# A change to a kernel

A Trainium2 kernel in raw Bass. Each change is traced through the code before it is run; then its result is given, and at the end why.

## The inputs

From the reference program:

~~~python
D_MODEL = 1024
BATCH = 1
SEQ = 512
DEPTH = 2
N_A = DEPTH // 2
N_B = DEPTH - N_A
HEAD_DIM = 64
MEM_LEN = 256
N_MEM_HEADS = 4
MEM_WIDTH = N_MEM_HEADS * HEAD_DIM
MIX_WIDTH = D_MODEL - MEM_WIDTH
CONV_CH = MIX_WIDTH
CONV_WIDTH = 31
N_FOX_HEADS = MIX_WIDTH // HEAD_DIM
D_FF = 2816
FFN_CONV_WIDTH = 3
BLOCK_Q = 128
RMS_EPS = 1e-6
LN_EPS = 1e-5
ROPE_THETA = 10000.0
N_SB_HEADS = D_MODEL // (2 * HEAD_DIM)
N_DSA_HEADS = D_MODEL // (2 * HEAD_DIM)
N_IDX_HEADS = 4
IDX_DIM = 64
DSA_TOPK_MAX = 256
N_DIFF_HEADS = D_MODEL // (2 * HEAD_DIM)
DIFF_DIM = HEAD_DIM
D_FF_2 = ((-(-8 * D_MODEL // 3)) + 255) // 256 * 256
SB_W = N_SB_HEADS * HEAD_DIM
DSA_W = N_DSA_HEADS * HEAD_DIM
EVEN_SPLITS = (SB_W, SB_W, SB_W, DSA_W, HEAD_DIM, HEAD_DIM, N_IDX_HEADS * IDX_DIM, IDX_DIM, N_IDX_HEADS)
EVEN_IN = sum(EVEN_SPLITS)
EVEN_OUT = SB_W + DSA_W
DIFF_W = N_DIFF_HEADS * 2 * DIFF_DIM
N_EVEN = (DEPTH + 1) // 2
N_ODD = DEPTH // 2
ALPHA = (2 * DEPTH) ** 0.25
def setup_inputs(seed=0):
    out = dict(first_inputs(seed))
    for name, value in second_inputs(seed + 1).items():
        if name != "x":
            out[name + "_2"] = value
    return out
def setup_inputs(seed=0):
    import zlib
    import numpy as np
    out = dict(_drawn_inputs(seed))
    spreads = {}
    factors = {'b_glu': 3.468,
     'ln_b': 3.742,
     'g_kv': 2.741,
     'g_mem': 8.0,
     'b_mod_2': 4.014,
     'lam_q1_2': 6.522,
     'lam_k1_2': 5.073,
     'lam_q2_2': 4.9,
     'lam_k2_2': 8.0,
     'subln_g_2': 22.841,
     'b_dw_f': 3.641}
    for name, (base, spread) in spreads.items():
        noise = np.random.default_rng([zlib.crc32(name.encode()), seed]).standard_normal(out[name].shape)
        drawn = base * np.exp(spread * noise) if base else spread * noise
        out[name] = jnp.asarray(drawn.astype(out[name].dtype))
    for name, factor in factors.items():
        out[name] = (out[name] * factor).astype(out[name].dtype)
    return out
~~~

## The kernel

This version passes the check below. Parts that the changes do not touch are left out, as marked.

~~~python
import itertools
import math
from contextlib import ExitStack
import concourse.bass as bass
from concourse import mybir
F32 = mybir.dt.float32
F32R = mybir.dt.float32r
I32 = mybir.dt.int32
ACT = mybir.ActivationFunctionType
ALU = mybir.AluOpType
AX = mybir.AxisListType
P = 128
D = 1024
KD = D // P
SEQ = 512
QT = SEQ // P
MEM = 256
DH = 64
# ... lines 19 to 25 left out
RING = 6
# ... lines 27 to 33 left out
SCALE = DH ** -0.5
# ... lines 35 to 42 left out
MOD_STRIP = 1024
MOD_PARTS = 12
# ... lines 45 to 49 left out
def build(nc, a, out):
    ctx = ExitStack()
    with ctx:
# ... lines 53 to 64 left out
        before = sb("before", [P, P])
        beforeR = sb("beforeR", [P, P], F32R)
        neg_tri = sb("neg_tri", [P, P])
        neg_ones = sb("neg_ones", [P, P])
# ... lines 69 to 124 left out
        with ExitStack() as side:
            keep = sb("keep", [P, 2, 1280], F32, side)
            stick_w = sb("stick_w", [P, 2, 1280], F32, side)
# ... lines 128 to 161 left out
        with ExitStack() as main:
            stQ = sb("stQ", [P, 4, SEQ], F32, main)
            spQ = sb("spQ", [P, 4, SEQ], F32, main)
            stK = sb("stK", [P, 4, SEQ], F32, main)
            ixQ = sb("ixQ", [P, 2, SEQ], F32, main)
            sb("even_end", [P, 2, SEQ], F32, main)
            stV = sb("stV", [P, QT, 512], F32, main)
# ... lines 169 to 186 left out
        def at(t, k, lo=0, hi=SEQ):
            return t[:, k, lo:hi] if isinstance(k, int) else t[:, bass.ds(k, 1), lo:hi].rearrange("p a n -> p (a n)")
        def span(t, lo, n):
            return t[:, :, lo:lo + n] if isinstance(lo, int) else t[:, :, bass.ds(lo, n)]
        class Signal:
            made = []
            def __init__(self, name, engine):
# ... lines 194 to 196 left out
                Signal.made.append(self)
            def reserve(self, n):
                first = self.count
                self.count += n
                return first
# ... lines 202 to 212 left out
        bank_read = [Signal("bank_read%d" % b, "pool") for b in range(RING)]
# ... lines 214 to 221 left out
        stick_z, stick_sum, stick_pv = Signal("stick_z", "pe"), Signal("stick_sum", "pe"), Signal("stick_pv", "pe")
# ... lines 223 to 234 left out
        stick_keep, stick_wt, relus = Signal("stick_keep", "act"), Signal("stick_wt", "act"), Signal("relus", "act")
# ... lines 236 to 242 left out
        stick_suffix, scored = Signal("stick_suffix", "dve"), Signal("scored", "dve")
# ... lines 244 to 255 left out
        class Strip:
            made = []
            landed = [0, 0]
            def __init__(self, form, kt, pieces, width, tokens, gain):
                self.n, self.slot, self.part = len(Strip.made), len(Strip.made) % 2, len(Strip.made) % SLOTS
                Strip.made.append(self)
# ... lines 262 to 264 left out
                wide = -(-tokens // (2 * P)) if form == "B" else -(-width // P)
                self.tiles = [Tile(self, f) for f in range(wide)]
                self.size = kt * width
            def load(self, sp):
                to = raw[:, self.slot, 0:self.size].rearrange("p (k c) -> p k c", k=self.kt)
                sp.wait_ge(weights_low.sem, START + self.n - 1)
                for lo, hi, src in self.pieces:
                    sp.dma_start(to[:, :, lo:hi], src).then_inc(raw_landed[self.slot], 16)
        class Tile:
            made = []
            ring = itertools.cycle(range(RING))
            def __init__(self, strip, f):
# ... lines 277 to 279 left out
                Tile.made.append(self)
                self.done = tile_done.reserve(1) + 1
                self.free = bank_read[self.bank].reserve(1)
                self.read = self.free + 1
            def groups(self):
                st = self.strip
                if st.form == "A":
                    def operands(wp, hp, k, lo=self.f * P):
                        return wp[:, st.part, k * st.width + lo:k * st.width + lo + P], hp[:, k, 0:st.tokens]
                    yield ps[:, self.bank, 0:st.tokens], operands
                else:
                    for j in range(2):
                        def operands(wp, hp, k, lo=(2 * self.f + j) * P):
                            return hp[:, k, lo:lo + P], wp[:, st.part, k * st.width:k * st.width + st.width]
                        yield ps[:, self.bank, j * st.width:j * st.width + st.width], operands
        def split_high(act, n):
# ... lines 296 to 301 left out
            if st.gain is None:
                last = act.activation(wH[:, st.part, 0:st.size], raw[:, st.slot, 0:st.size], ACT.Copy)
            else:
                for k in range(st.kt):
                    part = slice(k * st.width, k * st.width + st.width)
                    last = act.activation(wH[:, st.part, part], raw[:, st.slot, part], ACT.Copy, scale=col(st.gain[0], st.gain[1] + k))
            last.then_inc(weights_high.sem, 1)
        def split_low(dve, n):
# ... lines 310 to 313 left out
            if st.gain is None:
                last = dve.tensor_tensor(wL[:, st.part, 0:st.size], raw[:, st.slot, 0:st.size], wH[:, st.part, 0:st.size].bitcast(F32),
                                         ALU.subtract)
            else:
                for k in range(st.kt):
                    part = slice(k * st.width, k * st.width + st.width)
                    last = dve.scalar_tensor_tensor(wL[:, st.part, part], raw[:, st.slot, part], col(st.gain[0], st.gain[1] + k),
                                                    wH[:, st.part, part].bitcast(F32), ALU.mult, ALU.subtract)
            last.then_inc(weights_low.sem, 1)
        class Run:
            def __init__(self, form, count, kt, pieces, take, width=STRIP, tokens=SEQ, gain=None, order=None):
                self.form, self.kt, self.take = form, kt, take
                self.strips = [Strip(form, kt, pieces(s), width, tokens, gain(s) if gain else None) for s in range(count)]
                for s, st in enumerate(self.strips):
# ... lines 328 to 331 left out
            def tile_steps(self, pe, tile, srcH, srcL):
                n, last_group = tile.strip.n, None
                pe.wait_ge(bank_read[tile.bank].sem, tile.free)
                pe.wait_ge(weights_high.sem, START + n + 1)
                groups = list(tile.groups())
                for dst, operands in groups:
                    for t, (wp, hp) in enumerate(((wH, srcH), (wH, srcL), (wL, srcH))):
# ... lines 339 to 346 left out
            def multiply_gated(self, pe, pair, srcH, srcL, gate):
# ... lines 348 to 360 left out
                for i, k in enumerate(order[:together]):
                    gate.high(pe, k)
                    for tile in tiles:
                        if i == 0:
                            pe.wait_ge(bank_read[tile.bank].sem, tile.free)
# ... lines 366 to 375 left out
                for n, tile in enumerate(tiles):
# ... lines 377 to 409 left out
        def columns(w, lo, n, k0=0, kt=KD):
            return span(w.rearrange("(k p) c -> p k c", p=P)[:, k0:k0 + kt, :], lo, n)
        def plain(w, lo=0, k0=0, kt=KD):
            return lambda s: [(0, STRIP, columns(w, s * STRIP + lo, STRIP, k0, kt))]
# ... lines 414 to 425 left out
        class Take:
# ... lines 427 to 429 left out
            def numbered(self):
                return enumerate(self.run.strips)
# ... lines 432 to 453 left out
            def ready(self, pe, tile):
                pe.wait_ge(bank_read[tile.bank].sem, tile.read)
        class TakeCopy(Take):
            def __init__(self, dst, scale=1.0):
                self.dst, self.scale = dst, scale
            def scalar_take(self, act, s, st):
                tile = st.tiles[0]
                act.wait_ge(tile_done.sem, tile.done)
                act.activation(self.dst[:, 2 * s, :], ps[:, tile.bank, :], ACT.Copy, scale=self.scale).then_inc(bank_read[tile.bank].sem, 1)
            def vector_take(self, dve, s, st):
                tile = st.tiles[1]
                dve.wait_ge(tile_done.sem, tile.done)
                dve.tensor_scalar(self.dst[:, 2 * s + 1, :], ps[:, tile.bank, :], self.scale, None, ALU.mult).then_inc(bank_read[tile.bank].sem, 1)
        class TakeByScalar(Take):
            def __init__(self, dst, n=SEQ, first=0, scale=1.0):
                self.dst, self.n, self.first, self.scale = dst, n, first, scale
            def scalar_tile(self, act, tile):
                act.wait_ge(tile_done.sem, tile.done)
                act.activation(self.dst[:, self.first + tile.f, 0:self.n], ps[:, tile.bank, 0:self.n], ACT.Copy, scale=self.scale
                               ).then_inc(bank_read[tile.bank].sem, 1)
        class TakeScaled(Take):
            def __init__(self, dst, scale=lambda s: 1.0):
                self.dst, self.scale = dst, scale
            def vector_tile(self, dve, tile):
                dve.wait_ge(tile_done.sem, tile.done)
                dve.scalar_tensor_tensor(self.dst(tile.strip.s, tile.f), ps[:, tile.bank, :], self.scale(tile.strip.s), rstd[:, :], ALU.mult, ALU.mult
                                         ).then_inc(bank_read[tile.bank].sem, 1)
        class TakeValues(Take):
            def __init__(self, dst):
                self.dst = dst
            def halves(self, tile):
                w, s = tile.strip.width, tile.strip.s
                return (self.dst[:, 2 * tile.f:2 * tile.f + 2, s * w:s * w + w],
                        ps[:, tile.bank, 0:2 * w].rearrange("p (t c) -> p t c", t=2))
            def scalar_tile(self, act, tile):
                if tile.f == 0:
                    to, values = self.halves(tile)
                    act.wait_ge(tile_done.sem, tile.done)
                    act.activation(to, values, ACT.Copy).then_inc(bank_read[tile.bank].sem, 1)
            def vector_tile(self, dve, tile):
                if tile.f == 1:
                    to, values = self.halves(tile)
                    dve.wait_ge(tile_done.sem, tile.done)
                    dve.tensor_copy(to, values).then_inc(bank_read[tile.bank].sem, 1)
        class TakeScaledValues(Take):
            def __init__(self, dst, root):
                self.dst, self.root = dst, root
            def scalar_tile(self, act, tile):
# ... lines 502 to 508 left out
                last.then_inc(bank_read[tile.bank].sem, 1)
        class TakeMemV(Take):
            def __init__(self, layer):
                self.layer = layer
            def scalar_take(self, act, s, st):
                tile = st.tiles[0]
                act.wait_ge(tile_done.sem, tile.done)
                act.activation(memV[:, 2 * self.layer:2 * self.layer + 2, :], ps[:, tile.bank, 0:2 * MEM].rearrange("p (t c) -> p t c", t=2),
                               ACT.Copy).then_inc(bank_read[tile.bank].sem, 1)
        class TakeRope(Take):
# ... lines 519 to 535 left out
            def vector_tile(self, dve, tile):
# ... lines 537 to 539 left out
                dve.scalar_tensor_tensor(to, ps[:, tile.bank, :], scale, cosT[:, :], ALU.mult, ALU.mult
                                         ).then_inc(bank_read[tile.bank].sem, 1)
# ... lines 542 to 544 left out
            def ready(self, pe, tile):
                pe.wait_ge(rotated.sem, self.turned0 + self.number(tile) + 1)
        class TakeSparse(TakeRope):
# ... lines 548 to 554 left out
            def scalar_tile(self, act, tile):
                if (tile.strip.s, tile.f) in self.ROPED:
                    super().scalar_tile(act, tile)
                else:
                    act.wait_ge(tile_done.sem, tile.done)
                    act.activation(angle[:, 0, :], ps[:, tile.bank, :], ACT.Copy).then_inc(bank_read[tile.bank].sem, 1)
# ... lines 561 to 572 left out
        class TakeResidual(Take):
# ... lines 574 to 583 left out
            def scalar_take(self, act, s, st):
# ... lines 585 to 590 left out
                for tile in st.tiles:
                    k, x = 2 * s + tile.f, xT[:, 2 * s + tile.f, :]
                    act.wait_ge(bank_read[tile.bank].sem, tile.read)
# ... lines 594 to 598 left out
            def vector_take(self, dve, s, st):
                for tile in st.tiles:
                    t, x = ps[:, tile.bank, :], xT[:, 2 * s + tile.f, :]
                    dve.wait_ge(tile_done.sem, tile.done)
                    if self.gain is None:
                        dve.tensor_tensor(x, t, x, ALU.add).then_inc(bank_read[tile.bank].sem, 1)
                    else:
                        g = self.gain + 2 * s + tile.f
                        dve.scalar_tensor_tensor(x, t, mod_plus[:, g:g + 1], x, ALU.mult, ALU.add).then_inc(bank_read[tile.bank].sem, 1)
# ... lines 608 to 642 left out
        class TakeGlu(Take):
# ... lines 644 to 652 left out
            def vector_take(self, dve, s, st):
                value, gate_in = st.tiles
                dve.wait_ge(gates.sem, self.gate0 + s + 1)
                dve.sem_inc(bank_read[gate_in.bank].sem, 1)
                dve.scalar_tensor_tensor(conv_v[:, s, :], ps[:, value.bank, :], col("b_glu", s),
                                         tmpA[:, s % 2, :], ALU.add, ALU.mult).then_inc(bank_read[value.bank].sem, 1)
                dve.drain().then_inc(glu_done.sem, 1)
        class TakeForget(Take):
# ... lines 661 to 663 left out
            def scalar_tile(self, act, tile):
                act.wait_ge(bank_read[tile.bank].sem, tile.read)
# ... lines 666 to 669 left out
                act.activation(tmpA[0:FOX, 0, :], tmpA[0:FOX, 0, :], ACT.Exp, scale=-1.0)
                act.drain()
                act.activation(tmpA[0:FOX, 1, :], tmpA[0:FOX, 0, :], ACT.Ln, bias=1.0).then_inc(gates.sem, 1)
            def vector_tile(self, dve, tile):
                dve.wait_ge(tile_done.sem, tile.done)
                dve.tensor_tensor(gate[0:FOX, :], ps[0:FOX, tile.bank, :], rstd[0:FOX, :], ALU.mult
                                  ).then_inc(bank_read[tile.bank].sem, 1)
# ... lines 677 to 683 left out
        class TakeFF(Take):
# ... lines 685 to 725 left out
            def vector(self, dve):
# ... lines 727 to 729 left out
                for s in range(self.count + 1):
                    u, v = s % 2, (s - 1) % 2
                    if s < self.count:
# ... lines 733 to 735 left out
                        for tile in st.tiles:
                            dve.wait_ge(tile_done.sem, tile.done)
                            last = dve.tensor_tensor(ff_up[:, 2 * u + tile.f, :], ps[:, tile.bank, :], rstd[:, :], ALU.mult)
                            last.then_inc(bank_read[tile.bank].sem, 1)
# ... lines 740 to 764 left out
            def vector_plain(self, dve):
                for s, st in self.numbered():
# ... lines 767 to 770 left out
                    dve.sem_inc(bank_read[gate_in.bank].sem, 1)
                    dve.tensor_tensor(ff_tmp[:, s % 2, :], ps[:, value.bank, :], tmpB[:, s % 2, :], ALU.mult).then_inc(ff_prod.sem, 1)
                    dve.drain().then_inc(bank_read[value.bank].sem, 1)
# ... lines 774 to 829 left out
        class NormParts(Parts):
# ... lines 831 to 841 left out
            def tensor(self, pe):
# ... lines 843 to 848 left out
                if self.bname:
                    for tile in last:
                        pe.wait_ge(bank_read[tile.bank].sem, tile.read)
# ... lines 852 to 932 left out
        class Stage:
            apart = True
            def __init__(self):
                stages.append(self)
# ... lines 937 to 942 left out
        class Products(Stage):
            def __init__(self, prepare, *made, source=None, apart=False):
                super().__init__()
                self.prepare, self.runs, self.apart = prepare, made, apart
# ... lines 947 to 949 left out
            def tensor(self, pe):
                self.prepare.tensor(pe)
                for n, run in enumerate(self.runs):
                    run.multiply(pe, self.sourceH, self.sourceL, self.prepare.gate if n == 0 else None)
            def scalar(self, act):
                self.prepare.scalar(act)
                for run in self.runs:
                    run.take.scalar(act)
            def vector(self, dve):
                self.prepare.vector(dve)
                for run in self.runs:
                    run.take.vector(dve)
        class FeedForward(Stage):
            apart = False
            def __init__(self, prepare, up, down, last, gain=None, conv=None, aside=None, errands=None):
# ... lines 965 to 967 left out
                for n, (first, count) in enumerate(THIRDS):
                    go_up = Run("A", count, KD, up(first), TakeFF(first, conv))
                    go_down = Run("A", D // STRIP, count, plain(down, 0, first, count),
                                  last if first + count == FT else TakeResidual(gain, aside=aside, step0=n * (D // STRIP)))
                    self.parts.append((go_up, go_down))
# ... lines 973 to 981 left out
            def tensor(self, pe):
                self.prepare.tensor(pe)
                for n, (up, down) in enumerate(self.parts):
# ... lines 985 to 996 left out
        class Pair:
            def __init__(self, q, k, values, out, ready, keys=SEQ, masked=True, row=None, blend=False):
                self.q, self.k, self.values, self.out, self.ready = q, k, values, out, ready
# ... lines 1000 to 1020 left out
        class Mixed(Stage):
            def __init__(self, pairs, sets, fill=(), pace=None, values_ready=None, apart=False, source=(hH, hL), norm=None, beside=None):
# ... lines 1023 to 1025 left out
                self.units = [(n, pair, qt) for n, pair in enumerate(pairs) for qt in range(QT)]
# ... lines 1027 to 1033 left out
                self.before = [(bank_read[b], bank_read[b].count) for first in sets for b in (first, first + 1) if b < RING]
                self.plan(pace)
            def plan(self, pace):
                tiles = [t for run in self.fill for st in run.strips for t in st.tiles]
                ends, total = [], 0
                for t in tiles:
                    total += 3 * (2 if t.strip.form == "B" else 1)
                    ends.append(total)
                self.steps, done = [], 0
                upto = pace or self.slots
                for s in range(self.slots):
                    due = total if s >= upto else -(-total * (s + 1) // upto)
                    self.steps.append(due - done)
# ... lines 1047 to 1049 left out
                for s in range(self.slots):
                    done += self.steps[s]
                    for t, end in zip(tiles, ends):
                        if done - self.steps[s] < end <= done:
                            self.copies[s + 1].append(t)
                            self.takes[s + t.strip.run.take.lag].append(t)
# ... lines 1056 to 1065 left out
            def logits(self, pe, t):
# ... lines 1067 to 1070 left out
                if qt == 0:
                    pair.ready(pe)
                for hh in range(2):
                    lo = hh * DH
                    mm = pe.matmul(ps[:, bank + hh, 0:seen], pair.q[lo:lo + DH, qt * P:qt * P + P], pair.k[lo:lo + DH, 0:seen],
# ... lines 1076 to 1089 left out
            def value(self, pe, t):
# ... lines 1091 to 1100 left out
                for k in range(blocks):
                    for hh in range(pair.heads):
                        lo, rows = (0, P) if pair.blend else (hh * DH, DH)
                        mm = pe.matmul(ps[lo:lo + rows, OUT_BANK, qt * P:qt * P + P], pair.values(k, hh),
# ... lines 1105 to 1111 left out
            def tensor(self, pe):
                for signal, count in self.before:
                    pe.wait_ge(signal.sem, count)
# ... lines 1115 to 1133 left out
            def scalar(self, act):
                units = len(self.units)
                for s in range(self.slots + 1):
                    if 3 <= s <= units + 2 and self.units[s - 3][2] == QT - 1:
                        self.take_scalar(act, self.units[s - 3][0])
                    if s < units:
                        n, pair, qt = self.units[s]
                        seen, bank = self.seen(s), self.bank(s)
                        for hh in range(2):
# ... lines 1143 to 1145 left out
                            act.activation(to, ps[:, bank + hh, 0:seen] if pair.row is None else to, ACT.Exp, bias=neg_max[:, c:c + 1],
# ... lines 1147 to 1217 left out
        class NormGate(PairGate):
# ... lines 1219 to 1221 left out
            def high(self, pe, k):
                if k == 0:
                    pe.wait_ge(normed.sem, self.norm.normed0 + HeadNorm.FIRST)
                if k == 1:
                    self.norm.mean(pe, 1)
                if k == HeadNorm.FIRST:
                    self.norm.spread(pe, HeadNorm.FIRST)
                super().high(pe, k)
        class HeadNorm:
            FIRST = 6
            def attach(self, pairs):
# ... lines 1233 to 1236 left out
                self.heads = [range(0, self.FIRST), range(self.FIRST, n)]
                self.units = QT * n
                self.free = [(bank_read[b], bank_read[b].count) for b in range(3)]
                self.gate = NormGate(self, pairs)
                return self.gate
            def bank(self, n):
                return 2 * (n % 2) if n < self.FIRST else 13 - n
            def quarters(self, batch):
                return (acc, accq)[batch][:, 0:P]
            def mean(self, pe, batch):
                if batch == 0:
                    for signal, count in self.free:
                        pe.wait_ge(signal.sem, count)
# ... lines 1250 to 1254 left out
            def spread(self, pe, first):
                for n in (first, first + 1):
                    batch = 0 if n < self.FIRST else 1
# ... lines 1258 to 1260 left out
            def tensor_slot(self, pe, s):
                if s == QT * self.FIRST + 3:
                    self.mean(pe, 0)
                after = s - QT * self.FIRST
# ... lines 1265 to 1278 left out
            def scalar_slot(self, act, s):
                after = s - QT * self.FIRST
# ... lines 1281 to 1304 left out
            def vector_slot(self, dve, s):
                after = s - QT * self.FIRST
# ... lines 1307 to 1323 left out
        class GateRows:
            def __init__(self, forget, mixed, first):
                self.forget, self.mixed, self.first = forget, mixed, first
            def load(self, pool):
# ... lines 1328 to 1330 left out
                for p in range(FOX // 2):
                    if p >= 2:
                        pool.wait_ge(max_in.sem, self.mixed.max0 + 8 * (self.first + p - 1))
# ... lines 1334 to 1336 left out
        class Tokens:
# ... lines 1338 to 1340 left out
            def statistics(self, act, junk):
                for t, (src, to) in enumerate(self.tiles):
# ... lines 1343 to 1347 left out
            def scale(self, dve):
                for t, (src, to) in enumerate(self.tiles):
# ... lines 1350 to 1354 left out
        class TokenGate:
# ... lines 1356 to 1359 left out
            def turn(self, pe, k):
# ... lines 1361 to 1364 left out
                for t, (src, to) in enumerate(self.tokens.tiles):
# ... lines 1366 to 1396 left out
        class MemTurn:
# ... lines 1398 to 1401 left out
            def steps(self, pe):
                pe.wait_ge(normed.sem, self.tokens.normed0 + 2)
                pe.wait_ge(heads_taken.sem, self.raw_turn.taken0 + KD)
                for i in range(KD // 2):
                    pe.wait_ge(lows.sem, self.low0 + i - 1)
                    for h in range(2):
                        for t, (src, to) in enumerate(self.tokens.tiles):
# ... lines 1409 to 1424 left out
        class Modulation:
# ... lines 1426 to 1432 left out
            def load(self, pool, first, parts):
                for n in range(first * KD, (first + parts) * KD):
# ... lines 1435 to 1437 left out
                    layer, lo = p // (MOD_PARTS // 2), p % (MOD_PARTS // 2) * MOD_STRIP
                    pool.dma_start(mod_ring[:, u, :], a["w_mod_2"][layer][k * P:k * P + P, lo:lo + MOD_STRIP]).then_inc(mod_landed[u], 16)
            def add(self, dve, p, k):
                n = p * KD + k
                u = n % MOD_SLOTS
                dve.wait_ge(mod_landed[u], 16 * (n // MOD_SLOTS + 1))
                if k == 0:
                    dve.wait_ge(mod_formed.sem, self.formed0 + p)
                    dve.tensor_scalar(mod_acc[:, :], mod_ring[:, u, :], silu_c[:, k:k + 1], None, ALU.mult).then_inc(mod_free[u], 1)
                else:
                    dve.scalar_tensor_tensor(mod_acc[:, :], mod_ring[:, u, :], silu_c[:, k:k + 1], mod_acc[:, :], ALU.mult, ALU.add
                                             ).then_inc(mod_free[u], 1)
                if k == KD - 1:
                    dve.drain().then_inc(mod_summed.sem, 1)
                else:
                    dve.drain()
# ... lines 1454 to 1481 left out
        class ModulationShare:
# ... lines 1483 to 1486 left out
            def plan(self, strips):
                p, k, nearest = self.first, 0, self.SKIPPED
                for i, st in enumerate(strips):
# ... lines 1490 to 1518 left out
        class Conv:
# ... lines 1520 to 1523 left out
            def __init__(self):
# ... lines 1525 to 1528 left out
                for tiles, count in self.ROUNDS:
                    for _ in range(count):
                        self.plan.append([(j, TAPS - left[j]) for j in tiles])
                        for j in tiles:
                            left[j] -= 1
                            if not left[j]:
                                self.ended.append(j)
# ... lines 1536 to 1545 left out
            def taps(self, pe, mem_turn, glu):
                pe.wait_ge(lows.sem, mem_turn.low0 + KD // 2)
                for i, j in enumerate(self.BY_PE):
# ... lines 1549 to 1583 left out
        class ConvNorm(Parts):
            WIDTH = 1.0 / CONV
            def __init__(self, conv):
                self.conv, self.gate = conv, Gate(highs, lows, NCONV)
                self.free = [(bank_read[b], bank_read[b].count) for b in range(2)]
# ... lines 1589 to 1596 left out
            def sum_up(self, pe, j):
                if j == 0:
                    for signal, count in self.free:
                        pe.wait_ge(signal.sem, count)
# ... lines 1601 to 1669 left out
        class Opening(Stage):
# ... lines 1671 to 1690 left out
            def tensor(self, pe):
# ... lines 1692 to 1702 left out
                for run in self.mem:
                    for tile in run.strips[0].tiles:
                        for n, _ in enumerate(run.tile_steps(pe, tile, mH, mL)):
                            if n % 2:
                                next(side, None)
            def scalar(self, act):
# ... lines 1709 to 1725 left out
                for s, st in enumerate(self.glu.strips):
# ... lines 1727 to 1746 left out
                for n, run in enumerate(self.mem):
# ... lines 1748 to 1753 left out
            def vector(self, dve):
# ... lines 1755 to 1758 left out
                dve.tensor_copy(beforeR[:, :], before[:, :])
# ... lines 1760 to 1769 left out
                for s, st in enumerate(self.glu.strips):
# ... lines 1771 to 1801 left out
        class Angles:
            def __init__(self):
                self.ready0, self.made0 = angles_in.reserve(1), tables_made.reserve(1)
            def turn_back(self, dve, n, quarter, part):
                to, turns = angle[:, n, :], angle[:, 3, :]
                if part == 0:
# ... lines 1808 to 1838 left out
                    self.turn_back(dve, 2, 0.25, 0)
                if n == 4:
                    self.turn_back(dve, 2, 0.25, 1)
                    dve.drain().then_inc(angles_in.sem, 1)
                if n == 6:
                    dve.wait_ge(tables_made.sem, self.made0 + 1)
                    dve.tensor_scalar(sinT[:, :], sinT[:, :], rope_sign, None, ALU.mult)
                    dve.tensor_tensor(neg_lam, dot_exp[:, 1:2], dot_exp[:, 0:1], ALU.subtract)
                    dve.drain()
                    dve.tensor_scalar(neg_lam, neg_lam, LAMBDA_INIT, None, ALU.subtract)
            def scalar_step(self, act, n):
                if n == 5:
                    act.wait_ge(angles_in.sem, self.ready0 + 1)
                    act.activation(sinT[:, :], angle[:, 1, :], ACT.Sin)
                    act.activation(cosT[:, :], angle[:, 2, :], ACT.Sin)
                    act.activation(dot_exp, dots, ACT.Exp).then_inc(tables_made.sem, 1)
        class Choose:
            ROUNDS = TOPK // 8
            def __init__(self, sparse, strips):
                self.sparse, self.units = sparse, [(h, qt) for h in range(IDX) for qt in range(1, QT)]
                n = len(self.units)
                self.index0, self.relu0, self.used0 = index_in.reserve(n), relus.reserve(n), scored.reserve(n)
# ... lines 1861 to 1867 stand in the diff
                if i == 2:
                    pe.wait_ge(values_read.sem, self.sparse.read0 + 1)
                    for t in range(QT):
                        last = pe.transpose(ps[:, 7, t * P:t * P + P], angle[:, 0, t * P:t * P + P], ident[:, :])
                    last.then_inc(values_turned.sem, 1)
                    self.sparse.keys_ready(pe)
                    for n in (1, 2):
                        pe.wait_ge(rotated.sem, self.sparse.turned0 + n + 1)
                for n in self.scored_in.get(i, ()):
                    h, qt = self.units[n]
                    if n == 1:
                        pe.wait_ge(sparse_values.sem, self.values0 + 1)
                    pe.wait_ge(relus.sem, self.relu0 + n - 1)
                    lo, seen = h % 2 * DH, (qt + 1) * P
                    pe.matmul(ps[:, 6 + n % 2, 0:seen], ixQ[lo:lo + DH, h // 2, qt * P:qt * P + P], spK[lo:lo + DH, 1, 0:seen],
                              start=True, stop=True).then_inc(index_in.sem, 1)
            def scalar(self, act, st):
                i = self.order[st.n]
                if i == 1:
                    self.sparse.copy_keys(act)
                if i == 2:
                    act.wait_ge(values_turned.sem, self.turn0 + 1)
# ... lines 1890 to 1893 left out
                for n in self.scored_in.get(i, ()):
# ... lines 1895 to 1898 left out
                    act.activation(angle[:, n % 4, 0:seen], ps[:, 6 + n % 2, 0:seen], ACT.Relu, scale=SCALE).then_inc(relus.sem, 1)
            def vector(self, dve, st):
# ... lines 1901 to 1920 left out
                for _ in range(self.rounds_in.get(i, 0)):
                    self.round(dve)
            def round(self, dve):
                for qt in range(1, QT):
                    dve.max(top8[:, qt - 1, :], chosen[:, qt, 0:(qt + 1) * P])
                dve.drain()
                for qt in range(1, QT):
                    t = chosen[:, qt, 0:(qt + 1) * P]
                    dve.match_replace(t, top8[:, qt - 1, :], t, TAKEN)
                dve.drain()
            def rounds(self, dve, count):
                for _ in range(min(count, self.rounds_left)):
                    self.round(dve)
                self.rounds_left -= min(count, self.rounds_left)
            def finish(self, dve):
                for qt in range(1, QT):
                    t = chosen[:, qt, 0:(qt + 1) * P]
                    dve.tensor_scalar(t, t, LOWEST, MASKED, ALU.is_gt, ALU.mult)
        class Stick(Stage):
            apart = False
            FIRST = {0: 0, 1: 512, 3: 896, 2: 1024}
            PAIRS = 4
# ... lines 1943 to 1969 stand in the diff
                                  start=(k != 3), stop=True, skip_group_check=(k == 3))
                for h in range(2):
                    for k, f in self.FIRST.items():
                        last = pe.matmul(self.z(h)[:, f:f + P], identR[:, :], beforeR[:, :], start=False, stop=True, skip_group_check=True)
                    last.then_inc(stick_z.sem, 1)
            def sums(self, pe, i, h):
# ... lines 1976 to 2000 stand in the diff
                                         start=(k == 0), stop=(k == QT - 1))
                pe.drain().then_inc(stick_pv.sem, 1)
            def tensor(self, pe):
                for i in range(self.PAIRS):
                    self.logits(pe, i)
                    if i:
                        self.values(pe, i - 1)
                    self.sums(pe, i, 0)
                    self.sums(pe, i, 1)
                self.values(pe, self.PAIRS - 1)
            def take_high(self, act, i):
                act.wait_ge(stick_pv.sem, self.pv0 + i + 1)
                act.activation(gH[:, i, :], ps[:, self.bank(i), :], ACT.Copy).then_inc(highs.sem, 1)
            def scalar(self, act):
                fetch_table(act, ACT.Softplus)
                for i in range(self.PAIRS):
                    for h in range(2):
                        act.wait_ge(stick_z.sem, self.z0 + 2 * i + h + 1)
                        act.activation(keep[:, h, :], self.z(h)[:, 0:1280], ACT.Softplus).then_inc(stick_keep.sem, 1)
                    fetch_table(act, ACT.Exp)
# ... lines 2021 to 2028 stand in the diff
            def add_later(self, dve, i, h):
                kept, later = keep[:, h, :], suffix[:, h, :]
                one, two, three = self.FIRST[1], self.FIRST[2], self.FIRST[3]
                dve.wait_ge(stick_keep.sem, self.keep0 + 2 * i + h + 1)
                dve.tensor_tensor(later[:, 2 * P:3 * P], kept[:, two + P:two + 2 * P], kept[:, three:three + P], ALU.add)
                dve.tensor_tensor(later[:, 0:P], kept[:, one + P:one + 2 * P], kept[:, two:two + P], ALU.add)
                dve.drain()
                dve.tensor_tensor(later[:, P:2 * P], kept[:, one + 2 * P:one + 3 * P], later[:, 2 * P:3 * P], ALU.add)
                dve.drain().then_inc(stick_suffix.sem, 1)
            def take_low(self, dve, i):
                dve.wait_ge(highs.sem, self.gate.high0 + i + 1)
                dve.tensor_tensor(gL[:, i, :], ps[:, self.bank(i), :], gH[:, i, :].bitcast(F32), ALU.subtract).then_inc(lows.sem, 1)
            def vector(self, dve):
                for i in range(self.PAIRS):
                    self.add_later(dve, i, 0)
                    self.add_later(dve, i, 1)
                    if i:
                        self.take_low(dve, i - 1)
                    self.choose.rounds(dve, 2)
                self.choose.rounds(dve, Choose.ROUNDS)
                self.choose.finish(dve)
                self.take_low(dve, self.PAIRS - 1)
# ... lines 2051 to 2090 left out
        glu = Run("A", NCONV, KD, pairs_of(w, 0, w, CONV), TakeGlu())
        q_run = Run("A", 1, KD, plain(w, 2 * CONV), TakeByScalar(q_mem0, scale=SCALE))
        mem_runs = [Run("A", 1, KD, plain(mem_w[l]), TakeByScalar(memK, MEM, 2 * l), tokens=MEM) if kind == "k" else
                    Run("B", 1, KD, plain(mem_w[l], MEM), TakeMemV(l), tokens=MEM) for l in range(2) for kind in "kv"]
        opening = Opening(glu, q_run, mem_runs)
        def made(run, s, f):
            return lambda pe: run.take.ready(pe, run.strips[s].tiles[f])
        def both(first, second):
            def ready(pe):
                first(pe)
                second(pe)
            return ready
        def mem_pair(q, l, p, out, ready):
            return Pair(q, memK[:, 2 * l + p, :], lambda k, hh: memV[:, 2 * l + k, p * P + hh * DH:p * P + hh * DH + DH], out, ready,
# ... lines 2105 to 2115 left out
        Products(ConvGate(opening.norm, mem_mixed.gate), Run("A", 4, KD, plain(a["w_out"][0]), residual, order=[6, 7, 0, 1, 2, 3, 4, 5]), source=heads)
        use_banks(*range(RING))
# ... lines 2118 to 2122 left out
        def strip_of(m, lo):
            return [(0, STRIP, columns(m, lo, STRIP))]
        ahead = Run("A", 2, KD, lambda s: strip_of(w_b, CONV) if s == 0 else strip_of(w, 0),
                    TakeScaled(lambda s, f: (q_mem1 if s == 0 else foxK)[:, f, :], lambda s: SCALE if s == 0 else 1.0),
                    gain=lambda s: of_kv if s else of_q)
        fox_values = Run("B", 3, KD, plain(w, CONV), TakeScaledValues(foxV, root), gain=lambda s: of_kv)
        forget = Run("A", 1, KD, lambda s: [(0, FOX, columns(w, 2 * CONV, FOX)), (FOX, P, columns(w, 0, P - FOX))],
# ... lines 2130 to 2133 left out
        rest = Run("A", 5, KD, lambda s: strip_of(w_b if order[s][0] == "q" else w, order[s][1] * STRIP),
                   TakeScaled(lambda s, f: (foxQ if order[s][0] == "q" else foxK)[:, 2 * order[s][1] + f, :],
                              lambda s: SCALE if order[s][0] == "q" else 1.0),
# ... lines 2137 to 2147 left out
        def fox_values_ready(pe):
            for st in fox_values.strips:
                for tile in st.tiles:
                    fox_values.take.ready(pe, tile)
        mixed = Mixed([mem_pair(q_mem1[:, p, :], 1, p, 6 + p, made(ahead, 0, p)) for p in range(2)] + [fox_pair(p) for p in range(6)],
                      (3, 5), (rest,), pace=22, values_ready=fox_values_ready)
        rows, fox_mixed = GateRows(forget.take, mixed, 2), mixed
        use_banks(*range(RING))
        residual = TakeResidual(then="split", norm=("g_ffn", KD))
        Products(Gates(mixed.gate), Run("A", 4, KD, plain(a["w_out"][1]), residual), source=heads)
        last = TakeResidual(then="squares")
        conv_ff(1, residual, last)
        def modulate(l, chunk):
            return 48 * l + KD * chunk
        def gated_ff(l, residual, last):
            FeedForward(NormParts(residual, "ln_mix_g", KD * l, "ln_mix_b", modulate(l, 3), modulate(l, 4)),
                        lambda t: pairs_of(a["w_gate_2"][l], t * P, a["w_up_2"][l], t * P), a["w_down_2"][l], last, gain=modulate(l, 5))
        w_e = a["w_in_even_2"][0]
        prepare = NormParts(last, "g_final", 0, None, modulate(0, 0), modulate(0, 1))
        def sparse_strip(s):
            if s:
                return [(0, STRIP, columns(w_e, 2176, STRIP))]
            return [(0, 64, columns(w_e, 2048, 64)), (64, 128, columns(w_e, 2432, 64)),
                    (128, 192, columns(w_e, 2112, 64)), (192, 256, columns(w_e, 2436, 64))]
        sparse_run = Run("A", 2, KD, sparse_strip, TakeSparse(lambda s, f: ixQ[:, f, :] if s else spK[:, 0, :]))
# ... lines 2173 to 2179 stand in the diff
            run.errands = choose
        stick = Stick(choose, stick_runs)
        def sparse_pair(p):
            return Pair(spQ[:, p, :], spK[:, 0, :], lambda k, hh: spV[:, k, 0:DH], 4 + p,
                        both(made(sparse_q, p // 2, p % 2), sparse_run.take.keys_ready), row="chosen")
        def sparse_values_ready(pe):
# ... lines 2186 to 2192 stand in the diff
        w_o = a["w_in_odd_2"][0]
        def strip_pairs(first):
            return lambda s: pairs_of(w_o, 0, w_o, D)(first + s)
        def dif_take(first):
            return TakeRope(lambda s, f: (difK if f else difQ)[:, first + s, :], lambda f: 1.0 if f else SCALE)
        ahead = Run("A", 2, KD, strip_pairs(0), dif_take(0))
        dif_values = Run("B", 4, KD, plain(w_o, 2 * D), TakeValues(difV))
        Products(NormParts(last, "ln_ffn_g", 0, "ln_ffn_b", modulate(1, 0), modulate(1, 1)), ahead, dif_values)
        use_banks(0, 1, 2)
        rest = Run("A", 6, KD, strip_pairs(2), dif_take(2))
        def dif_pair(p):
            run, s = (ahead, p) if p < 2 else (rest, p - 2)
            return Pair(difQ[:, p, :], difK[:, p, :], lambda k, hh: difV[:, k, p * P:p * P + P], p,
                        both(made(run, s, 0), made(run, s, 1)), blend=True)
        def dif_values_ready(pe):
            for st in dif_values.strips:
                for tile in st.tiles:
                    dif_values.take.ready(pe, tile)
        mixed = Mixed([dif_pair(p) for p in range(8)], (3, 5), (rest,), pace=24, values_ready=dif_values_ready, norm=HeadNorm())
        use_banks(*range(RING))
        residual, last = TakeResidual(modulate(1, 2), "sums"), TakeResidual(modulate(1, 5), "sums")
        Products(Gates(mixed.gate), Run("A", 4, KD, plain(a["w_out_odd_2"][0]), residual), source=heads)
# ... lines 2215 to 2217 left out
        for name, v in vectors:
            r0, n = row_of[name], v.shape[0]
            while n:
                m = min(n, P - r0 % P)
                k = r0 - row_of[name]
                (vector_loads if r0 // P else first_vector_loads).append((vec_rows[r0 % P:r0 % P + m, r0 // P, :], v[k:k + m, :]))
# ... lines 2224 to 2237 left out
        def _(pool):
# ... lines 2239 to 2245 left out
            pool.memset(before[:, :], 0.0)
            pool.memset(neg_tri[:, :], -1.0)
            pool.memset(neg_ones[:, :], -1.0)
# ... lines 2249 to 2254 left out
            pool.affine_select(out=before[:, :], in_=before[:, :], compare_op=ALU.is_ge, fill=MASKED, base=-1,
                               pattern=[[1, P]], channel_multiplier=-1)
            pool.affine_select(out=neg_tri[:, :], in_=neg_tri[:, :], compare_op=ALU.is_ge, fill=0.0, base=0,
# ... lines 2258 to 2264 left out
            for n, name in enumerate(("lam_q1_2", "lam_k1_2", "lam_q2_2", "lam_k2_2")):
# ... lines 2266 to 2273 left out
        def _(pe):
            start_signals(pe, "pe")
            barriers = 0
            for n, stage in enumerate(stages):
# ... lines 2278 to 2284 left out
        def _(act):
# ... lines 2286 to 2290 left out
            for n, stage in enumerate(stages):
# ... lines 2292 to 2298 left out
        def _(dve):
            start_signals(dve, "dve")
            barriers = 0
            for n, stage in enumerate(stages):
# ... lines 2303 to 2312 left out
def kernel(**inputs):
# ... lines 2314 to 2321 left out
    aps = {name: nc.dram_tensor(name, v.shape, mybir.dt.from_np(v.dtype), kind="ExternalInput").ap() for name, v in arrays.items()}
# ... lines 2323 to 2325 left out
~~~

## The check

Each version is built for the chip and then run in the instruction-level simulator with its race detector on. The run must end, and the outputs must be finite and agree with the reference within bounds. A version can fail by a data race, a semaphore race, a deadlock, NaN or inf, wrong values, a read of memory that it has not written, or a refusal by the build. The simulator fills memory that was never written with NaN and refuses most reads of bytes that still belong to an earlier tile.

## Change 1, to the kernel above

~~~diff
--- before.py
+++ after.py
@@ -1861,7 +1861,7 @@
                 self.turn0, self.values0 = values_turned.reserve(1), sparse_values.reserve(1)
                 self.order = {st.n: i for i, st in enumerate(strips)}
                 self.scored_in = {2: range(0, n // 2), 3: range(n // 2, n)}
-                self.rounds_in = {4: 2, 5: 2, 6: 2, 7: 2, 8: 1, 9: 1}
+                self.rounds_in = {4: 1, 5: 1, 6: 2, 7: 2, 8: 2, 9: 2}
                 self.rounds_left = self.ROUNDS - sum(self.rounds_in.values())
             def tensor(self, pe, st):
                 i = self.order[st.n]
@@ -1943,27 +1943,30 @@
             def __init__(self, choose, runs):
                 super().__init__()
                 self.choose, self.runs = choose, runs
-                self.free = [(bank_read[b], bank_read[b].count) for b in range(RING)]
+                self.free = {b: (bank_read[b], bank_read[b].count) for b in range(RING)}
                 n = 2 * self.PAIRS
                 self.z0, self.keep0, self.suffix0 = stick_z.reserve(n), stick_keep.reserve(n), stick_suffix.reserve(n)
-                self.sum0, self.wt0, self.pv0 = stick_sum.reserve(n), stick_wt.reserve(n), stick_pv.reserve(self.PAIRS)
+                self.sum0, self.wt0, self.pv0 = stick_sum.reserve(2 * n), stick_wt.reserve(2 * n), stick_pv.reserve(self.PAIRS)
                 self.gate = Gate(highs, lows, self.PAIRS)
             def z(self, h):
                 return ps[:, 3 * h:3 * h + 3, :].rearrange("p b n -> p (b n)")
             def bank(self, i):
                 return 7 - i % 2
+            def taken(self, pe, run):
+                for st in run.strips:
+                    for tile in st.tiles:
+                        run.take.ready(pe, tile)
             def logits(self, pe, i):
                 if i == 0:
-                    for signal, count in self.free:
-                        pe.wait_ge(signal.sem, count)
-                    for run in self.runs:
-                        for st in run.strips:
-                            for tile in st.tiles:
-                                run.take.ready(pe, tile)
-                else:
-                    pe.wait_ge(stick_wt.sem, self.wt0 + 2 * i)
+                    for run in self.runs[0:2]:
+                        self.taken(pe, run)
                 for k, f in self.FIRST.items():
                     n = SEQ - k * P
+                    if i == 0:
+                        for b in (f // SEQ, 3 + f // SEQ):
+                            pe.wait_ge(self.free[b][0].sem, self.free[b][1])
+                    else:
+                        pe.wait_ge(stick_wt.sem, self.wt0 + 4 * i - (1 if k == 0 else 0))
                     for h in range(2):
                         lo = h * DH
                         pe.matmul(self.z(h)[:, f:f + n], stK[lo:lo + DH, i, k * P:k * P + P], stQ[lo:lo + DH, i, k * P:SEQ],
@@ -1976,25 +1979,28 @@
                 z, kept, later = self.z(h), keep[:, h, :], suffix[:, h, :]
                 def add(to, weights, values):
                     return pe.matmul(to, weights[:, :], values, start=False, stop=True, skip_group_check=True)
+                one, two, three = self.FIRST[1], self.FIRST[2], self.FIRST[3]
                 pe.wait_ge(stick_keep.sem, self.keep0 + 2 * i + h + 1)
-                for k, f in self.FIRST.items():
-                    n = SEQ - k * P
-                    add(z[:, f:f + n], neg_tri, kept[:, f:f + n])
-                one, two, three = self.FIRST[1], self.FIRST[2], self.FIRST[3]
+                add(z[:, 0:SEQ], neg_tri, kept[:, 0:SEQ])
+                add(z[:, P:2 * P], neg_ones, kept[:, one:one + P])
+                pe.wait_ge(stick_suffix.sem, self.suffix0 + 2 * i + h + 1)
+                add(z[:, 2 * P:4 * P], neg_ones, later[:, 0:2 * P]).then_inc(stick_sum.sem, 1)
+                add(z[:, one:two], neg_tri, kept[:, one:two])
+                add(z[:, two:two + 2 * P], neg_tri, kept[:, two:two + 2 * P])
                 add(z[:, two + P:two + 2 * P], neg_ones, kept[:, three:three + P])
                 add(z[:, one + P:one + 2 * P], neg_ones, kept[:, two:two + P])
-                add(z[:, P:2 * P], neg_ones, kept[:, one:one + P])
-                pe.wait_ge(stick_suffix.sem, self.suffix0 + 2 * i + h + 1)
-                add(z[:, one + 2 * P:one + 3 * P], neg_ones, later[:, 2 * P:3 * P])
-                add(z[:, 2 * P:4 * P], neg_ones, later[:, 0:2 * P]).then_inc(stick_sum.sem, 1)
+                add(z[:, one + 2 * P:one + 3 * P], neg_ones, later[:, 2 * P:3 * P]).then_inc(stick_sum.sem, 1)
             def values(self, pe, i):
-                pe.wait_ge(stick_wt.sem, self.wt0 + 2 * i + 2)
+                pe.wait_ge(stick_wt.sem, self.wt0 + 4 * i + 3)
                 if i == 0:
+                    self.taken(pe, self.runs[2])
                     pe.wait_ge(relus.sem, self.choose.relu0 + len(self.choose.units))
                 if i >= 2:
                     pe.wait_ge(lows.sem, self.gate.low0 + i - 1)
                 for k in range(QT):
                     f, n = self.FIRST[k], SEQ - k * P
+                    if k == 1:
+                        pe.wait_ge(stick_wt.sem, self.wt0 + 4 * i + 4)
                     for h in range(2):
                         lo = i * P + h * DH
                         last = pe.matmul(ps[h * DH:h * DH + DH, self.bank(i), k * P:SEQ], stV[:, k, lo:lo + DH], stick_w[:, h, f:f + n],
@@ -2021,8 +2027,9 @@
                     if i:
                         self.take_high(act, i - 1)
                     for h in range(2):
-                        act.wait_ge(stick_sum.sem, self.sum0 + 2 * i + h + 1)
-                        act.activation(stick_w[:, h, :], self.z(h)[:, 0:1280], ACT.Exp).then_inc(stick_wt.sem, 1)
+                        for part, (lo, hi) in enumerate(((0, SEQ), (SEQ, 1280))):
+                            act.wait_ge(stick_sum.sem, self.sum0 + 4 * i + 2 * h + part + 1)
+                            act.activation(stick_w[:, h, lo:hi], self.z(h)[:, lo:hi], ACT.Exp).then_inc(stick_wt.sem, 1)
                     if i < self.PAIRS - 1:
                         fetch_table(act, ACT.Softplus)
                 self.take_high(act, self.PAIRS - 1)
@@ -2173,7 +2180,7 @@
         stick_runs = [Run("A", 2, KD, plain(w_e, 0), TakeCopy(stQ, SCALE)), Run("A", 2, KD, plain(w_e, 512), TakeCopy(stK)),
                       Run("B", 2, KD, plain(w_e, 1024), TakeValues(stV))]
         sparse_q = Run("A", 2, KD, plain(w_e, 1536), TakeRope(lambda s, f: spQ[:, 2 * s + f, :], lambda f: SCALE))
-        even_runs = [sparse_run] + stick_runs + [sparse_q]
+        even_runs = [sparse_run, stick_runs[0], sparse_q, stick_runs[1], stick_runs[2]]
         Products(prepare, *even_runs)
         choose = Choose(sparse_run.take, [st for run in even_runs for st in run.strips])
         for run in even_runs:
@@ -2186,7 +2193,7 @@
             pe.wait_ge(sparse_values.sem, choose.values0 + 1)
             pe.wait_ge(lows.sem, stick.gate.low0 + 3)
         mixed = Mixed([sparse_pair(p) for p in range(4)], (1, 3, 5), values_ready=sparse_values_ready)
-        mixed.before.append((stick_wt, stick.wt0 + 2 * stick.PAIRS))
+        mixed.before.append((stick_wt, stick.wt0 + 4 * stick.PAIRS))
         residual, last = TakeResidual(modulate(0, 2), "sums"), TakeResidual(modulate(0, 5), "sums")
         Products(Gates(stick.gate, mixed.gate), Run("A", 4, KD, plain(a["w_out_even_2"][0]), residual), source=heads)
         gated_ff(0, residual, last)
~~~

### Trace

1. Hunks in order.
- `rounds_in`: DVE top-8 rounds per strip position, on `chosen` and `top8`.
- `self.free` becomes a dict over banks 0 to 5. `stick_sum` and `stick_wt` reserve `2 * n`.
- New `taken`. `logits` waits on two runs, then per bank, with new `stick_wt` counts.
- `sums`: adds on z reordered and merged, with two `stick_sum` increments per head.
- `values`: waits at +3 and +4, and waits for the third run here.
- `scalar`: Exp split at column 512, with two `stick_wt` increments.
- `even_runs`: execution order changed; strips, tiles and their semaphore counts are involved.
- `mixed.before`: count becomes `4 * PAIRS`.

2. Rounds. Before: 2+2+2+2+1+1 = 10. After: 1+1+2+2+2+2 = 10. `rounds_left` is unchanged, and every round still lies on the DVE queue after position 3. Closed by the equal sum.

3. Counts. n = 8, so 16 values are reserved on each signal. ACT increments `stick_wt` at 4i+1 (h0 part 0), 4i+2 (h0 part 1), 4i+3 (h1 part 0), 4i+4 (h1 part 1). PE increments `stick_sum` twice in `sums(i, 0)` and twice in `sums(i, 1)`. ACT waits for `sum0 + 4 * i + 2 * h + part + 1`: 1, 2, 3, 4 for i = 0 and 13 to 16 for i = 3. The orders match, and `mixed.before` waits for 16, the last value.

4. Can `logits(i)` overwrite z still being read? For k = 0 it writes banks 0 and 3 after 4i-1, which is h1 part 0 of the previous pair; both part-0 reads are then complete. For i = 1 that is 3, for i = 3 it is 11. The other k wait for 4i, after banks 4 and 5 have been read. The remaining ACT read (banks 4, 5) does not meet PE writes to banks 0 and 3. Closed by `(1 if k == 0 else 0)`.

5. First pair's banks. f = 0 waits for banks 0 and 3; f = 512 and 896 for 1 and 4; f = 1024 for 2 and 5. All six are covered before `stick_z` is incremented. The bits: k = 1 starts bank 1, k = 3 then goes without start into columns 384 to 511 of that bank, which the Trainium skill's PSUM page says overwrites where the bit is clear. This order is kept.

6. Are the merged sums the same? `z[:, one:two]` is 512 to 1024, exactly the k = 1 and k = 3 spans and one bank. `two:two + 2 * P` is 1024 to 1280, in bank 2. The `neg_ones` adds to P:2P, 2P:4P, one+P, one+2P and two+P are all still there with the same operands. Both uses of `later` follow the `stick_suffix` wait. Part 0 receives all three of its adds before the first increment; later adds go to banks 3h+1 and 3h+2, while ACT reads bank 3h. No collision and no missing term.

7. `values(i)`. k = 0 reads `stick_w` columns 0 to 511 of both heads, ready at 4i+3. k = 1, 2, 3 read columns from 512 on, after the wait at 4i+4. The next overwrite of `stick_w` waits for a `stick_sum` issued after `values(i-1)` on PE, whose matmuls complete in order. `keep` of pair i+1 is written after `stick_z`, which follows both sums of pair i. `stV` is waited on by `self.taken(pe, self.runs[2])`, before the first read of it. These close.

8. The reordered runs. When are strip numbers, banks and counts assigned? `Strip.__init__` sets `self.n ... = len(Strip.made)` and makes its tiles; `Tile.__init__` does `self.free = bank_read[self.bank].reserve(1)` and `tile_done.reserve(1) + 1`. `Run.__init__` builds the strips at once. So numbering follows construction: `sparse_run`, the three `stick_runs`, then `sparse_q`. The diff leaves these construction lines alone.
Relative to this stage:
- `sparse_run`: strips 0, 1, tiles 0 to 3.
- stQ: strips 2, 3, tiles 4 to 7.
- stK: strips 4, 5, tiles 8 to 11.
- stV: strips 6, 7, tiles 12 to 15 (form B, 512 tokens, two tiles each).
- `sparse_q`: strips 8, 9, tiles 16 to 19.
The new list executes strips 0, 1, 2, 3, 8, 9, 4, 5, 6, 7.

9. Follow PE into strip 8. `Products.tensor` does `for n, run in enumerate(self.runs)` and `run.multiply(...)`; the body of `multiply` is left out, but the per-tile step is printed: `pe.wait_ge(bank_read[tile.bank].sem, tile.free)`. `Tile.ring` cycles over six banks, the assignment itself being in a left-out line. Tile 16 shares its bank with tiles 10 and 4. Its `free` is the count after tile 10 has been taken. At this point tile 4 is the last one multiplied in that bank, so the count is one short.

10. Can anything else supply that increment? Tile 10 is in strip 5, the second stK strip. Its take waits for `tile_done.sem` at `tile.done`, and its matmuls are on the PE queue behind `sparse_q`. ACT and DVE walk the runs in the same new order, so they stand at the `sparse_q` takes, waiting for `tile_done` of tile 16. The printed `bank_read` increments are by takes, and no other queue multiplies tile 10. The cycle is PE on `bank_read`, takes on PE.

11. The weight side: `pe.wait_ge(weights_high.sem, START + n + 1)` asks strip 8 to be split, so all splits up to 8 are needed. `load` of strip n waits for `weights_low` at `START + n - 1`, a sequence by construction number. Where splits are issued relative to takes is left out, so this is a second possible block, not needed for the finding.

12. Does `Choose` repair the numbering? `self.order = {st.n: i ...}` only maps numbers to positions for the errands; it changes no `free`, `done`, slot or bank. `TakeCopy` and the others also use the constructed values. The left-out `Products` lines are not seen to renumber anything, and counts were reserved before it was called.

13. Weighing. The Stick split is consistent in counts, banks and contents. The reordered `even_runs` disagrees with reservations made at construction, and PE stops at the first tile of `sparse_q` on every schedule, before Stick begins. The forecast is a hang.

Verdict before the run: it deadlocks (chance of passing: 4 in 100).

### Result

The version deadlocked.

~~~text
DeadlockException: Deadlock detected!
simulate(): machine quiescent with 8 timeline(s) still parked — deadlock:
  Core 0: DVE waits for ACT, ACT waits for SP, SP waits for DVE.
  Core 0: DVE is stuck at I-19726 (TensorTensor, kernel.py:315): weights_high (Sem122) is 120 and must be >= 125. ACT I-15904 (Activation, kernel.py:303) would add 1, but comes 1 instruction after I-15903, where ACT is stuck; 91 more instructions would add to it.
  Core 0: ACT is stuck at I-15903 (EventSemaphore, just before kernel.py:303): raw_landed0 (Sem115) is 1312 and must be >= 1344. SP I-325 (DMACopy, kernel.py:272) would add 16, but SP is stuck at it; 70 more instructions would add to it.
  Core 0: SP is stuck at I-325 (DMACopy, kernel.py:272): weights_low (Sem123) is 120 and must be >= 121. DVE I-19726 (TensorTensor, kernel.py:315) would add 1, but DVE is stuck at it; 91 more instructions would add to it.
  Core 0: PE is stuck at I-7672 (EventSemaphore, just before kernel.py:343): bank_read2 (Sem126) is 51 and must be >= 52. ACT I-15941 (Activation, kernel.py:462) would add 1, but comes 29 instructions after I-15903, where ACT is stuck; 33 more instructions would add to it.
  Core 0: PL is stuck at I-21485 (EventSemaphore, just after kernel.py:1439): barrier_Pool_Activation_PE_DVE_SP_gather (Sem96) is 0 and must be >= 4. ACT I-21476 (Drain, just after kernel.py:2081) would add 1, but comes 866 instructions after I-15903, where ACT is stuck; 3 more instructions would
~~~

## Trying a fix

Steps 9 to 11 found it: PE is one short on bank_read2 (51 of 52). DVE and ACT want strip 10, the first after this stage (weights_high 125; raw_landed0 1344, two loads short), while SP holds strip 8 at weights_low 121. Construction must follow `even_runs`, whose new order is the change's aim.

~~~diff
--- before.py
+++ after.py
@@ -2178,7 +2178,7 @@
                     (128, 192, columns(w_e, 2112, 64)), (192, 256, columns(w_e, 2436, 64))]
         sparse_run = Run("A", 2, KD, sparse_strip, TakeSparse(lambda s, f: ixQ[:, f, :] if s else spK[:, 0, :]))
-        stick_runs = [Run("A", 2, KD, plain(w_e, 0), TakeCopy(stQ, SCALE)), Run("A", 2, KD, plain(w_e, 512), TakeCopy(stK)),
-                      Run("B", 2, KD, plain(w_e, 1024), TakeValues(stV))]
+        stick_runs = [Run("A", 2, KD, plain(w_e, 0), TakeCopy(stQ, SCALE))]
         sparse_q = Run("A", 2, KD, plain(w_e, 1536), TakeRope(lambda s, f: spQ[:, 2 * s + f, :], lambda f: SCALE))
+        stick_runs += [Run("A", 2, KD, plain(w_e, 512), TakeCopy(stK)), Run("B", 2, KD, plain(w_e, 1024), TakeValues(stV))]
         even_runs = [sparse_run, stick_runs[0], sparse_q, stick_runs[1], stick_runs[2]]
         Products(prepare, *even_runs)
~~~

Strips 4 and 5 become `sparse_q`, 6 and 7 stK, 8 and 9 stV, so loads, splits, matmuls and takes all run in number order. The totals per bank are unchanged, and `stick_runs` keeps its indices. The remaining risk is any scratch shared by `TakeRope` and `Choose`, now closer together, whose lines are left out, and a fault in the Stick split that never ran. Both seem less likely than a pass. Chance of passing: 80 in 100.

The patched version passed the check.

The run confirms that building `sparse_q` third, before the stK and stV runs, removes the deadlock, and the Stick part then passes in the simulator; the patched version was not run on a chip. The patch cures the fault and adds no wait. It keeps every hunk of the change. No hunk was tested alone. The forecast's worry about shared scratch rests on left-out lines, and the pass shows no fault there.

## Why change 1 failed

The rule comes from the code: strip numbers and the counts of `tile_done` and `bank_read` are ordinals, fixed when `Run.__init__` builds its strips, so runs must be built in the order in which they execute. Before the change `even_runs` listed them as built, `sparse_q` last, and that protected the loads, splits and takes. On a chip the same unsatisfiable waits would hang; the Trainium skill's page on debugging hangs names unsatisfiable semaphore waits as a usual cause.

The trace in hindsight. The forecast of a hang was right. Steps 8 and 9 decided it: construction order against execution order, and a bank count one short.

Step 10 is false in "they stand at the `sparse_q` takes, waiting for `tile_done` of tile 16": ACT is stuck on `raw_landed0` and DVE on `weights_high`, both for the split of strip 10, the first after this stage. The reported ring is DVE, ACT, SP, without PE, so "PE on `bank_read`, takes on PE" is not it.

Step 11 called the weight side "a second possible block"; it is the reported ring, and the patched version does not have it. That step, and step 9 on the bank assignment, rested partly on left-out lines. The pass shows no fault in the simulator in the parts that steps 2 to 7 traced.

To carry over. When a change reorders how runs execute, check whether their strip numbers, tile banks and semaphore counts were fixed at construction, and trace the loader and the split queues through the first strip that is out of order as well as the consumer.
